# A change to a kernel

A Trainium2 kernel in Tile. Each change is traced through the code before it is run; then its result is given, and at the end why.

## The inputs

From the reference program:

~~~python
D_MODEL = 1024
BATCH = 1
SEQ = 512
DEPTH = 2
HEAD_DIM = 64
N_Q_HEADS = 8
N_KV_HEADS = 2
GQA_GROUP = N_Q_HEADS // N_KV_HEADS
WINDOW = 128
ROPE_THETA = 10000.0
RET_HEADS = 4
RET_QK_DIM = 128
RET_V_DIM = 2 * RET_QK_DIM
RET_CHUNK = 128
RET_THETA = 10000.0
D_FF = 4 * D_MODEL
EPS = 1e-6
ATT_Q = N_Q_HEADS * HEAD_DIM
ATT_KV = N_KV_HEADS * HEAD_DIM
RET_QK = RET_HEADS * RET_QK_DIM
RET_V = RET_HEADS * RET_V_DIM
SPLIT_SIZES = (ATT_Q, ATT_KV, ATT_KV, RET_QK, RET_QK, RET_V, RET_V, D_MODEL, D_MODEL)
W_IN = sum(SPLIT_SIZES)
SPLIT_POINTS = tuple(int(v) for v in np.cumsum(SPLIT_SIZES)[:-1])
kernel_name = "hybrid_swa_sink_retention_gated"
_drawn_inputs = setup_inputs
def setup_inputs(seed: int = 0) -> dict:
    key = jax.random.key(seed)
    ks = jax.random.split(key, 12)
    f32 = jnp.float32
    def nrm(k, shape, fan_in):
        return jax.random.normal(k, shape, f32) * (fan_in ** -0.5)
    return {
        "x": jax.random.normal(ks[0], (BATCH, SEQ, D_MODEL), f32),
        "g_mix": 1.0 + 0.05 * jax.random.normal(ks[1], (DEPTH, D_MODEL), f32),
        "w_in": nrm(ks[2], (DEPTH, D_MODEL, W_IN), D_MODEL),
        "sinks": 0.5 * jax.random.normal(ks[3], (DEPTH, N_Q_HEADS), f32),
        "w_a": nrm(ks[4], (DEPTH, ATT_Q, D_MODEL), ATT_Q),
        "w_b": nrm(ks[5], (DEPTH, RET_V, D_MODEL), RET_V),
        "w_out": nrm(ks[6], (DEPTH, D_MODEL, D_MODEL), D_MODEL),
        "g_mlp": 1.0 + 0.05 * jax.random.normal(ks[7], (DEPTH, D_MODEL), f32),
        "w_up": nrm(ks[8], (DEPTH, D_MODEL, D_FF), D_MODEL),
        "w_down": nrm(ks[9], (DEPTH, D_FF, D_MODEL), D_FF),
        "g_final": 1.0 + 0.05 * jax.random.normal(ks[10], (D_MODEL,), f32),
    }
def setup_inputs(seed=0):
    import zlib
    import numpy as np
    out = dict(_drawn_inputs(seed))
    spreads = {}
    factors = {'sinks': 7.584}
    for name, (base, spread) in spreads.items():
        noise = np.random.default_rng([zlib.crc32(name.encode()), seed]).standard_normal(out[name].shape)
        drawn = base * np.exp(spread * noise) if base else spread * noise
        out[name] = __import__('jax').numpy.asarray(drawn.astype(out[name].dtype))
    for name, factor in factors.items():
        out[name] = (out[name] * factor).astype(out[name].dtype)
    return out
~~~

## The kernel

This version passes the check below. Parts that the changes do not touch are left out, as marked.

~~~python
from contextlib import ExitStack
from functools import partial
import numpy as np
import concourse.bass as bass
import concourse.tile as tile
from concourse import mybir
from concourse._compat import with_exitstack
from concourse.masks import make_identity
F32 = mybir.dt.float32
F32R = mybir.dt.float32r
AF = mybir.ActivationFunctionType
ALU = mybir.AluOpType
# ... lines 13 to 16 left out
D = 1024
KD = D // P
DEPTH = 2
# ... lines 20 to 47 left out
PARKED = (("w_b", 0), ("w_b", 2), ("w_out", 6), ("w_up", 4), ("w_up", 6))
VALUES = (("w_in", 22), ("sum", 0), ("sum", 1), ("w_in", 24), ("sum", 2), ("sum", 3), ("w_in", 32))
H = T // 2
CROSSED = (0, 1, 4, 5, 2, 3, 6, 7)
def unit_order(last):
    def plain(name, *at):
        return [(name, i) for i in range(*at)]
    def pairs(src, *firsts):
        return [("pair", j, part, src) for j in firsts for part in range(4)]
    if last:
        order = plain("w_in", 22) + plain("w_a", 4)
        order += [("value", block, u) for block in range(len(VALUES)) for u in range(2)]
        order += plain("w_in", 26, 30) + plain("w_in", 34, 46)
    else:
        order = plain("w_in", 26) + plain("w_a", 4) + plain("w_in", 26, 46)
    order += pairs("w_b", 0, 2) + plain("w_b", 4, 8)
    order += plain("w_out", 2) + pairs("w_out", 2, 4, 6)
    for what, q, i in mlp_sequence():
        if what == "first":
            order += plain("w_up", 4)
        elif what == "pair":
            order += pairs("w_up", 8 * q + 2 * i)
        elif what == "down":
# ... lines 71 to 74 left out
def mlp_sequence():
    seq = [("first", 0, 0), ("pair", 0, 2), ("pair", 0, 3)]
    for q in range(3):
        for i in range(4):
            seq += [("down", q, i), ("pair", q + 1, i)]
    return seq + [("last", 3, 0)]
def wide(chunk):
    return FIRST_WIDE <= chunk < LAST_WIDE
# ... lines 83 to 103 left out
def decoder(ctx, tc, xT, x_first, w_in, w_a, w_b, w_out, w_up, w_down, tables, decay, band, triangles, g_last, out):
    nc = tc.nc
    weights = {"w_in": w_in, "w_a": w_a, "w_b": w_b, "w_out": w_out, "w_up": w_up, "w_down": w_down}
    const = ctx.enter_context(tc.tile_pool(name="const", bufs=1))
    wpool = ctx.enter_context(tc.tile_pool(name="wpool", bufs=3))
    tmp = ctx.enter_context(tc.tile_pool(name="tmp", bufs=6))
# ... lines 110 to 115 left out
    def temp(name="t"):
        return tmp.tile([P, T], F32, tag="t", name=name)
    def big(name, dtype=F32):
        return tmp.tile([P, 2, T], dtype, tag="big", name=name, bufs=7)
    def bank(pool, name):
        return pool.tile([P, T], F32, tag=pool.name, name=name)
    n_gain, n_sink = 2 * DEPTH * KD, DEPTH * N_Q
    little_x = const.tile([P, P + KD * T], F32, name="x")
# ... lines 124 to 128 left out
    slots = Slots([const.tile([P, 4, T], F32R, name=f"r{i}") for i in range(14)])
    spill, aside = (dram.tile([P, KD, T], F32, name=n) for n in ("spill", "aside"))
# ... lines 131 to 137 left out
        return wpool.tile([P, UNIT], F32, tag="raw", name="raw")
# ... lines 139 to 143 left out
    def load_until(n):
        while state["loaded"] < min(n, len(order)):
            i = state["loaded"]
            layer, name, j = order[i][:3]
            if name == "pair":
                load_part(i)
            elif name == "value":
# ... lines 151 to 160 left out
    AHEAD_VALUES = tuple(("w_in", k) for k in range(KD // 2))
    park = {at: dram.tile([P, 4, T], F32, name="park_%s_%d" % at) for at in PARKED + AHEAD_VALUES}
    def is_parked(i):
        return order[i][1] == "pair" and (order[i][4], order[i][2]) in park
    def load_part(i):
        layer, _, j, part, src = order[i]
        one, two = (weights[src][layer, j + a] for a in range(2))
# ... lines 168 to 179 left out
        elif part == 1:
            raws[i] = big("raw2").rearrange("p a t -> p (a t)")
            nc.sync.dma_start(raws[i][:, RIGHT], one[:, RIGHT])
    def load_value(i):
        layer, _, block, u = order[i]
        name, n = VALUES[block]
        raws[i] = raw_tile()
        if name == "w_in":
            nc.sync.dma_start(raws[i], w_in[layer, n + u])
        else:
            for j, side in enumerate((LEFT, RIGHT)):
                nc.sync.dma_start(raws[i][:, side], park["w_in", 2 * u + j][:, n, :])
    def raws_ahead(layer, src, j):
        two = [big("ahead").rearrange("p a t -> p (a t)") for _ in range(2)]
        if src == "w_in":
            at = (LEFT, RIGHT)[j % 2]
            for side, one, other in ((LEFT, 22, 32), (RIGHT, 24, 30)):
                nc.sync.dma_start(two[0][:, side], w_in[layer, one + j // 2][:, at])
                nc.sync.dma_start(two[1][:, side], w_in[layer, other + j // 2][:, at])
# ... lines 199 to 202 left out
    def sums_ahead(src, j, two):
        w1, w2 = two
        s1 = temp("ahead1")
        nc.vector.tensor_tensor(s1, w2[:, RIGHT], w2[:, LEFT], ALU.add)
# ... lines 207 to 211 left out
    def add_part(i):
        part = order[i][3]
        if part == 0:
            w2 = raws[i + 3]
            nc.vector.tensor_tensor(raws[i][:, RIGHT], w2[:, RIGHT], w2[:, LEFT], ALU.add)
        elif part == 1:
            w1 = raws[i - 1]
            nc.vector.tensor_tensor(raws[i][:, LEFT], w1[:, RIGHT], w1[:, LEFT], ALU.subtract)
        elif part == 2:
            raws[i] = big("raw3").rearrange("p a t -> p (a t)")
# ... lines 222 to 224 left out
    def split_until(n):
        while state["split"] < min(n, len(order)):
            i = state["split"]
            load_until(i + 3)
            paired = order[i][1] == "pair"
# ... lines 230 to 240 left out
                    wpool.tile([P, UNIT + P], F32R, tag=n, name=n)[:, a : a + UNIT] for n, a in zip(("hi", "lo"), first)
                )
            for at in (LEFT,) if paired and order[i][3] == 3 else halves(i):
                if i == 0 and at.start == 0:
                    nc.vector.tensor_copy(hi[:, at], raw[:, at])
                else:
                    nc.scalar.activation(hi[:, at], raw[:, at], AF.Copy)
# ... lines 248 to 263 left out
    nc.scalar.activation(eps, f32(ones)[:, 0:1], AF.Copy, scale=EPS)
    warm = bank(ps_aux, "warm")
    for _ in range(WARM):
# ... lines 267 to 284 left out
    def split(hi, lo, src, scale=None):
        if scale is None:
            nc.scalar.activation(hi, src, AF.Copy)
            nc.vector.tensor_tensor(lo, src, f32(hi), ALU.subtract)
        else:
            nc.scalar.activation(hi, src, AF.Copy, scale=scale)
            nc.vector.scalar_tensor_tensor(lo, src, scale, f32(hi), ALU.mult, ALU.subtract)
    xs, x_homes = [], []
    def new_input():
        x_homes[:] = [slots.four() for _ in range(KD // 2)]
        xs[:] = [(x_homes[k // 2][0][:, k % 2, :], x_homes[k // 2][0][:, 2 + k % 2, :]) for k in range(KD)]
# ... lines 296 to 313 left out
    def chunk(name, layer, moving, evacuate, rate=1.0):
        hi, lo = unit(name, layer)
        n = len(moving)
        ps = bank(ps_mm, "mm")
        pairs = [((hi[:, k * P : (k + 1) * P], lo[:, k * P : (k + 1) * P]), moving[k]) for k in range(n)]
        advance(rate)
        products(ps, pairs[: n // 2], True, False)
        advance(rate)
        products(ps, pairs[n // 2 :], False, True)
        evacuate(ps)
    def group(name, layer, moving, evacuates, meanwhile=None):
        banks = [bank(ps_mm, "mm") for _ in range(4)]
        for u in range(4):
            hi, lo = unit(name, layer)
            for j in range(2):
                k = 2 * u + j
                for c, ps in enumerate(banks):
                    cols = slice(j * T + c * P, j * T + (c + 1) * P)
                    products(ps, [((hi[:, cols], lo[:, cols]), moving[k])], k == 0, k == KD - 1)
# ... lines 333 to 338 left out
    def two_chunks(name, layer, moving, evacuates, meanwhile=None):
        banks = [bank(ps_mm, "mm") for _ in range(2)]
        for u in range(2):
            hi, lo = unit(name, layer)
            for j in range(4):
                k = 4 * u + j
                for c, ps in enumerate(banks):
                    cols = slice((2 * j + c) * P, (2 * j + c + 1) * P)
                    products(ps, [((hi[:, cols], lo[:, cols]), moving[k])], k == 0, k == KD - 1)
# ... lines 348 to 352 left out
    def square_sum(acc, src, first):
        if first:
            nc.scalar.activation(acc, src, AF.Square)
        else:
            sq = temp("sq")
            nc.scalar.activation(sq, src, AF.Square)
            nc.vector.tensor_tensor(acc, acc, sq, ALU.add)
    def sum_parts(acc, folded=True):
        sh = tmp.tile([P, T], F32R, tag="sh", name="sh", bufs=1)
        if folded:
            upper, lower = slice(0, P // 2), slice(P // 2, P)
            rest = temp("rest")[upper, :]
            nc.scalar.activation(rest, acc[lower, :], AF.Copy)
            nc.vector.tensor_tensor(rest, rest, acc[upper, :], ALU.add)
# ... lines 367 to 371 left out
    def inverse_rms_apart(both, n, dest):
# ... lines 373 to 375 left out
        own = temp("own")[:, :P]
# ... lines 377 to 383 left out
    def inverse_rms_halved(both, n, dest):
# ... lines 385 to 387 left out
        own = temp("own")[:, : T // 2]
# ... lines 389 to 392 left out
        for rows, cols in sides:
            for there, _ in sides:
                nc.scalar.activation(dest[there, cols], own[rows, :], AF.Copy)
# ... lines 396 to 402 left out
    def scaled_input(k, which):
        split(*xs[k], x[:, k, :], gain[:, which * KD + k : which * KD + k + 1])
    def squared_input(k, which):
        if k == 0:
            acc_of[which] = tmp.tile([P, T], F32, tag="acc", name="acc", bufs=1)
# ... lines 408 to 417 left out
    def turns(f):
        four = x[:, 4 * f : 4 * f + 4, :]
        two = []
        def turn(n):
            if f:
                two[:] = two[1:] or [both[:, i, :] for both in [big("turned")] for i in range(2)]
            new = two[0] if f else temp("turned")
# ... lines 425 to 431 left out
    def end(layer, uT):
        homes.extend(slots.four()[0] for _ in range(4))
        gains = [temp("gains") for _ in range(2)]
        for f in range(2):
            nc.sync.dma_start(gains[f], g_last[:, f * T : (f + 1) * T])
        two = [big("x0") for _ in range(2)]
        x0 = [two[b // 2][:, b % 2, :] for b in range(NB)]
        sums = [small.tile([P, 8], F32, tag="st", name="st") for _ in range(NB)]
# ... lines 440 to 449 left out
        banks = [bank(ps_mm, "mm") for _ in range(NB)]
        for u in range(4):
            weights = unit("w_down", layer)
            split_until(state["next"] + 2 + u)
            for j in range(2):
                k = 2 * u + j
                for b, ps in enumerate(banks):
                    multiply(ps, k, b, weights, k == 0, k == KD - 1)
        steps = [(b, at) for b in range(NB) for at in ((slice(0, T),) if b < NB - 1 else (slice(0, H), slice(H, T)))]
        def seeded(b, at):
            ps = bank(ps_mm, "mm")[:, : at.stop - at.start]
            nc.scalar.activation(by_rows(ps), by_tokens(1, b)[:, at.start // P : at.stop // P, :], AF.Copy)
            return ps
        units = [unit("w_down", layer) for _ in range(4)]
        ahead = seeded(*steps[0])
        for b, ps in enumerate(banks):
            so_far = sums[b][:, 0:1]
            nc.vector.tensor_tensor(by_rows(x0[b]), by_tokens(0, b), by_rows(ps), ALU.add)
            nc.scalar.activation(temp("sq"), x0[b], AF.Square, accum_out=so_far)
            nc.vector.tensor_scalar(so_far, so_far, 1.0 / D, EPS, ALU.mult, ALU.add)
            nc.vector.tensor_tensor(x0[b], x0[b], gains[0], ALU.mult)
        for i, (b, at) in enumerate(steps):
            ps = ahead
            if i + 1 < len(steps):
                ahead = seeded(*steps[i + 1])
            for k in range(KD):
# ... lines 476 to 478 left out
            nc.scalar.activation(temp("sq")[:, at], ps, AF.Square, accum_out=more)
            if at.start == 0:
                o = temp("o")
            nc.vector.tensor_tensor(o[:, at], ps, gains[1][:, at], ALU.mult)
            if at.stop < T:
                nc.vector.scalar_tensor_tensor(so_far, more, 1.0 / D, so_far, ALU.mult, ALU.add)
# ... lines 485 to 489 left out
            nc.scalar.activation(x0[b][:, first], x0[b][:, first], AF.Copy, scale=more)
# ... lines 491 to 494 left out
    to_load, to_sum = [(0, *at) for at in PARKED], []
    def load_ahead():
        if to_load:
            to_sum.append((*to_load[0][1:], raws_ahead(*to_load.pop(0))))
    def sum_ahead():
        if to_sum:
            with tc.issue_after(last_low[0]):
                sums_ahead(*to_sum.pop(0))
    def ahead():
        sum_ahead()
        load_ahead()
    def layer_body(layer):
        last_layer = layer == DEPTH - 1
# ... lines 508 to 515 left out
        def sum_input(by_form, b, ks):
            (b11, b12), (b21, b22) = ((t[:, :, :H], t[:, :, H:]) for t in b)
            f = [big("sums").rearrange("p a (b t) -> p (a b) t", t=H) for _ in range(2)]
# ... lines 519 to 528 left out
        def scaled_pair(ks, which):
            b = [big("xg") for _ in range(2)]
            for part, g in ((0, ks), (1, ks + 4)):
                for i in range(2):
                    col = which * KD + g + i
                    nc.scalar.activation(b[part][:, i, :], x[:, g + i, :], AF.Copy, scale=gain[:, col : col + 1])
# ... lines 535 to 541 left out
        def narrow_pair(pool, step, form, block, put):
# ... lines 543 to 547 left out
            b, a, e = (bank(pool, "mm")[:, :H] for _ in range(3))
            eu, z = temp("eu"), big("z")
            part = unit("pair", layer)
            multiply(a, part, True, block(0, 0))
            ins = nc.scalar.activation(b, a, AF.Copy).ins
            step(ins)
            multiply(e, part, False, form(0))
            ins = nc.scalar.activation(eu[:, :H], e, AF.Copy).ins
            step(ins)
            part = unit("pair", layer)
            multiply(b, part, True, form(1), False)
            ins = nc.scalar.activation(eu[:, H:], b, AF.Copy).ins
# ... lines 560 to 562 left out
            part = unit("pair", layer)
            multiply(b, part, True, form(2), False)
            ins = nc.vector.tensor_tensor(z[:, 1, SECOND], b, eu[:, :H], ALU.add).ins
            step(ins)
            multiply(e, part, False, block(1, 1), False)
            ins = nc.vector.tensor_tensor(z[:, 0, SECOND], e, eu[:, H:], ALU.add).ins
            step(ins)
            part = unit("pair", layer)
# ... lines 571 to 574 left out
        def scaled_tables(i):
            raw, t = big("rawtab"), big("tab")
# ... lines 577 to 579 left out
        def rotate(ps, tabs, early=False):
            a, b = temp("rot"), temp("rot2")
            nc.scalar.activation(b[0:64, :], ps[64:128, :], AF.Copy)
            nc.scalar.activation(b[64:128, :], ps[0:64, :], AF.Copy)
            if early:
                nc.scalar.activation(a, ps, AF.Copy)
            nc.vector.tensor_tensor(a, a if early else ps, tabs[0], ALU.mult)
            nc.vector.tensor_tensor(b, b, tabs[1], ALU.mult)
            nc.vector.tensor_tensor(a, a, b, ALU.add)
            return a
        q_t = [slots.four() for _ in range(2)]
# ... lines 591 to 598 left out
        def stats():
            rms_mix.finish()
            attn_tabs.extend(scaled_tables(0))
        def squares():
            for k in range(KD):
# ... lines 604 to 607 left out
        def rstd_columns():
            for b in range(NB):
                own = temp("sm")[:, :P]
                nc.vector.tensor_tensor_reduce(
                    own, rstd()[:, b * P : (b + 1) * P], ident, 1.0, 0.0, ALU.mult, ALU.add, rcol[:, b : b + 1]
# ... lines 613 to 617 left out
        def put_k(ps):
            r = rotate(ps, attn_tabs, layer == 0)
            lo = big("klo")[:, 0, :]
            for g in range(N_KV):
                nc.scalar.activation(kh[g], r, AF.Copy)
# ... lines 623 to 626 left out
        def put_v(ps):
            r = big("v")[:, 0, :]
            if layer == 0:
                nc.scalar.activation(r, ps, AF.Copy)
            nc.vector.tensor_tensor(r, r if layer == 0 else ps, rstd(), ALU.mult)
            v_box.append(r)
        def turn_v():
# ... lines 634 to 637 left out
            for g in range(N_KV):
# ... lines 639 to 643 left out
                nc.scalar.activation(high[:, :, own], src, AF.Copy)
        qlo = []
        def put_q(c):
            def put(ps):
                r = rotate(ps, attn_tabs, layer == 0 and c < 2)
                if c % 2 == 0:
                    qlo[:] = [big("qlo")]
                lo = qlo[0][:, c % 2, :]
                for g in range(N_KV):
                    nc.scalar.activation(q_s[g][:, c, :], r, AF.Copy)
# ... lines 654 to 657 left out
        all_of(group(
            "w_in",
            layer,
            xs,
# ... lines 662 to 664 left out
        chunk("w_in", layer, xs, put_q(2))
        chunk("w_in", layer, xs, put_q(3))
        turn_v()
        a_t = [slots.four() for _ in range(2)]
        a_h, a_l = a_t[0][0], a_t[1][0]
        def attention():
            p_t = [slots.four() for _ in range(2)]
# ... lines 672 to 692 left out
            def weighted(n):
                at = slice(n * P, (n + 1) * P)
                both = big("whole")
                rest, whole = both[:, 0, :], both[:, 1, :]
                for g in range(N_KV):
# ... lines 698 to 706 left out
                    nc.scalar.activation(rest[own, :], po[other, :], AF.Copy)
                    nc.vector.tensor_tensor(whole[own, :], po[own, :], rest[own, :], ALU.add)
                split(a_h[:, :, at], a_l[:, :, at], whole.rearrange("p (c q) -> p c q", q=P))
            for n in range(NB):
# ... lines 711 to 713 left out
                for c in range(4):
# ... lines 715 to 725 left out
                    if c % 2 == 0:
                        two = big("sm")
                    sm = two[:, c % 2, :]
                    if n == 0:
                        low = temp("low")[:, : 2 * P].rearrange("p (g k) -> p g k", g=2)
                        own = mask[:, P:].unsqueeze(1).broadcast_to([P, 2, P])
                        four = ps.rearrange("p (g a k) -> p g a k", g=2, a=2)
                        nc.vector.tensor_tensor(low, four[:, :, 1, :], own, ALU.add)
# ... lines 734 to 736 left out
                    for g in range(N_KV):
                        nc.vector.tensor_tensor_reduce(
# ... lines 739 to 743 left out
                            ALU.add,
# ... lines 745 to 753 left out
                    nc.vector.tensor_tensor(rc, su, es, ALU.add)
                    nc.vector.reciprocal(rc, rc)
                    if n > 0:
                        nc.vector.tensor_tensor(s3[:, :, :P], s3[:, :, :P], s3[:, :, P:], ALU.add)
# ... lines 758 to 769 left out
            while pend:
                transposed(*pend.pop(0))
                yield
            weighted(NB - 1)
            for t in q_t + p_t:
                slots.give(*t[1])
            slots.give(*k_s, *v_s)
        last_exp = []
        background.append(attention())
        def gate(dest):
            def put(ps):
                nc.vector.tensor_tensor(dest, ps, rstd(), ALU.mult)
                nc.scalar.activation(dest, dest, AF.Sigmoid)
            return put
        mixed = [x[:, c, :] for c in range(KD)]
        def put_gate(c):
            def put(ps):
                nc.vector.tensor_tensor(mixed[c], ps, rstd(), ALU.mult)
            return put
        for c in range(KD):
            chunk("w_in", layer, xs, put_gate(c), PACE)
        rq, rk = {}, {}
        ret_tabs = []
        def put_ret(box, h):
            def put(ps):
                if not ret_tabs:
                    ret_tabs.extend(scaled_tables(1))
                hi, lo = slots.one(), slots.one()
                split(view(hi), view(lo), rotate(ps, ret_tabs))
                box[h] = (hi, lo)
            return put
        def qk(h, rate=1.0, between=lambda: None):
            chunk("w_in", layer, xs, put_ret(rk, h), rate)
            between()
            chunk("w_in", layer, xs, put_ret(rq, h), rate)
        rv = {}
        def values(pair, between=lambda: None):
            banks = [bank(ps_mm, "rv") for _ in range(NB)]
            for u in range(4):
                hi, lo = unit("w_in", layer)
                for j in range(2):
                    k = 2 * u + j
                    cols = slice(j * T, (j + 1) * T)
                    for b, ps in enumerate(banks):
                        at = slice(b * P, (b + 1) * P)
                        products(
                            ps, [(tuple(m[:, at] for m in xs[k]), (hi[:, cols], lo[:, cols]))], k == 0, k == KD - 1
                        )
                    advance()
                if u == 0:
                    between()
            for b, ps in enumerate(banks):
                hi, lo = slots.one(), slots.one()
                split(view(hi), view(lo), ps, rcol[:, b : b + 1])
                rv[pair, b] = (hi, lo)
        def raw_forms(by_form, ks):
            b = [big("xr") for _ in range(2)]
            for part, g in ((0, ks), (1, ks + 4)):
                nc.sync.dma_start(b[part], spill[:, g : g + 2, :])
                for i in range(2):
                    col = g_mix * KD + g + i
                    nc.scalar.activation(b[part][:, i, :], b[part][:, i, :], AF.Copy, scale=gain[:, col : col + 1])
# ... lines 832 to 838 stand in the diff
                rv[pair, n] = (hi, lo)
            def multiply(two, moving, start):
                for u in range(2):
                    hi, lo = unit("value", layer)
                    for i in range(2):
                        k, cols = 2 * u + i, slice(i * T, (i + 1) * T)
                        for j, ps in enumerate(two):
                            m = moving[k][:, :, j * P : (j + 1) * P]
                            pair = ((m[:, 0, :], m[:, 1, :]), (hi[:, cols], lo[:, cols]))
# ... lines 848 to 874 stand in the diff
                if i % 2 == 0:
                    two = rg_tiles[i // 2] = big("z")
                    rg[i], rg_next[i + 1] = two[:, 0, :], two[:, 1, :]
                else:
                    rg[i] = rg_next.pop(i)
                nc.vector.tensor_tensor(rg[i], ps, rstd(), ALU.mult)
                if i >= 4:
                    silu(i)
            return put
        def silu(i):
            nc.scalar.activation(rg[i], rg[i], AF.Silu)
        ret = {}
        def at(both, part, j):
            if j == NB - 1:
                return view(both[0][2])[:, T // 2 + part * P : T // 2 + (part + 1) * P]
            return view(both[part][j])[:, : T - j * P]
        class Head:
            def __init__(self, h):
                self.h = h
            def scores(self, js):
                h = self.h
                if js[0] == 0:
                    self.dm = tmp.tile([P, T], F32, tag="acc", name="dm", bufs=1)
                    nc.sync.dma_start(self.dm, decay[:, h, :])
                    self.s = [[slots.one() for _ in range(3)] for _ in range(2)]
                (qh_, ql_), (kh_, kl_) = ([view(s) for s in box[h]] for box in (rq, rk))
                for j in js:
                    n = T - j * P
                    ps = bank(ps_aux, "ret")
                    rows = slice(j * P, (j + 1) * P)
                    s = temp("s")
                    (tile_h, at_h), (tile_l, at_l) = rq[h]
                    if j == NB - 1 and tile_h is tile_l and at_l > at_h:
                        both = tile_h[:, at_h : at_l + 1 : at_l - at_h, j * P :]
                        nc.tensor.matmul(ps[:, : 2 * P], kh_[:, rows], both, start=True, stop=True)
                        nc.tensor.matmul(
                            ps[:, :P], kl_[:, rows], qh_[:, j * P :], start=False, stop=True, skip_group_check=True
                        )
                        nc.scalar.activation(s[:, :P], ps[:, P : 2 * P], AF.Copy)
                        nc.vector.tensor_tensor(s[:, :P], s[:, :P], ps[:, :P], ALU.add)
                        nc.vector.tensor_tensor(s[:, :P], s[:, :P], self.dm[:, :P], ALU.mult)
                    else:
                        pairs = [((kh_[:, rows], kl_[:, rows]), (qh_[:, j * P :], ql_[:, j * P :]))]
                        products(ps[:, :n], pairs, True, True)
                        nc.vector.tensor_tensor(s[:, :n], ps[:, :n], self.dm[:, :n], ALU.mult)
                    split(at(self.s, 0, j), at(self.s, 1, j), s[:, :n])
                if js[-1] == NB - 1:
                    slots.give(*rq.pop(h), *rk.pop(h))
                    self.rr, self.sq = [], []
            def outputs(self, e):
                h = self.h
                ps = bank(ps_aux, "r")
                cols = slice((h % 2) * RET_V + e * P, (h % 2) * RET_V + (e + 1) * P)
                for j in range(NB):
                    vhi, vlo = (view(s) for s in rv[h // 2, j])
                    parts = [at(self.s, part, j) for part in range(2)]
                    if j < NB - 1:
                        products(ps[:, j * P :], [((vhi[:, cols], vlo[:, cols]), parts)], j == 0, j == NB - 2)
                last = bank(ps_aux, "last")
                both = view(self.s[0][2])[:, T // 2 :]
                nc.tensor.matmul(last[:, : 2 * P], vhi[:, cols], both, start=True, stop=True)
                nc.tensor.matmul(last[:, :P], vlo[:, cols], both[:, :P], start=False, stop=True, skip_group_check=True)
                if e == 0:
                    self.both = big("rr")
                r = self.both[:, e, :]
                nc.scalar.activation(r, ps, AF.Copy)
                for a in range(2):
                    nc.vector.tensor_tensor(r[:, T - P :], r[:, T - P :], last[:, a * P : (a + 1) * P], ALU.add)
                q = temp("sq")
                nc.scalar.activation(q, r, AF.Square)
                self.rr.append(r)
                self.sq.append(q)
                if e == 1:
                    slots.give(*self.s[0], *self.s[1])
                    if h % 2:
                        for j in range(NB):
                            slots.give(*rv.pop((h // 2, j)))
                    nc.vector.tensor_tensor(q, self.sq[0], q, ALU.add)
                    self.parts = sum_parts(q)
            def norm(self):
                self.inv = temp("inv")
                (inverse_rms if self.h == 3 else inverse_rms_apart)(self.parts, RET_V, self.inv)
            def finish(self):
                h = self.h
                for e in range(2):
                    z = rg.pop(2 * h + e)
                    nc.vector.tensor_tensor(z, z, self.inv, ALU.mult)
                    nc.vector.tensor_tensor(z, self.rr[e], z, ALU.mult)
                    hi, lo = slots.one(), slots.one()
                    split(view(hi), view(lo), z)
                    ret[2 * h + e] = (hi, lo)
        def retention(pair):
            two = [Head(2 * pair), Head(2 * pair + 1)]
            for head in two:
                for js in ((0, 1), (2, 3)):
                    head.scores(js)
                    yield
            two[0].outputs(0)
            yield
            two[0].outputs(1)
            yield
            two[1].outputs(0)
            yield
            yield
            two[0].norm()
            yield
            two[1].outputs(1)
            yield
            yield
            yield
            two[1].norm()
            yield
            yield
            while 4 * pair + 3 not in rg:
                yield
            for head in two:
                head.finish()
                yield
            for i in (pair, pair + 2):
                homes_r[i] = forms_home()
                by_form_r[i] = homes_r[i][1]
            sum_input(by_form_r, [rg_tiles[2 * pair], rg_tiles[2 * pair + 1]], 2 * pair)
        homes_r, by_form_r = [None] * 4, [None] * 4
        qk(0, PACE)
        for i in range(4):
            chunk("w_in", layer, xs, put_rg(i), PACE)
        load_ahead()
        load_ahead()
        drain()
        rstd_columns()
        with tc.issue_after(last_exp[0]):
            for hs in (slice(0, T // 2), slice(T // 2, T)):
                nc.scalar.activation(x[:, :, hs], x[:, :, hs], AF.Sigmoid)
            for i in range(4):
                silu(i)
# ... lines 1010 to 1018 stand in the diff
        aT = [(a_h[:, c, :], a_l[:, c, :]) for c in range(4)]
        for u in range(4):
            hi, lo = unit("w_a", layer)
            for j in range(2):
                c = 2 * u + j
                ps = bank(ps_mm, "mm")
                pairs = []
                for k in range(4):
                    cols = slice(k * 256 + j * P, k * 256 + (j + 1) * P)
# ... lines 1028 to 1035 stand in the diff
            all_values(form_of(by_form_v))
# ... lines 1037 to 1044 stand in the diff
            qk(3)
            values(1)
# ... lines 1047 to 1053 stand in the diff
                if c % 2 == 0:
                    fresh[:] = [big("gb")]
                gate(fresh[0][:, c % 2, :])(ps)
                if c % 2:
# ... lines 1058 to 1064 stand in the diff
            c = len(gates)
            two = big("gate")
            nc.sync.dma_start(two, aside[:, c : c + 2, :])
            gate_tiles.append(two)
            gates.extend(two[:, j, :] for j in range(2))
        ms = {}
        def split_mixed(c, m):
            hi, lo = slots.one(), slots.one()
            split(view(hi), view(lo), m)
            ms[CROSSED[c]] = (hi, lo)
        def put_mixed(c):
            def put(ps):
                m = gates[c]
                nc.vector.tensor_tensor(m, ps, m, ALU.mult)
                nc.vector.tensor_tensor(m, m, mixed[CROSSED[c]], ALU.add)
                split_mixed(c, m)
            return put
        rT = [tuple(view(s) for s in ret[k]) for k in range(KD)]
        delayed = []
        def delayed_step():
            turn = iter(range(6))
            def step(ins):
                now = next(turn)
                if now in (2, 4) and delayed:
                    with tc.issue_after(ins):
                        delayed.pop(0)()
            return step
        def mixed_pair(c):
            gate_tile()
            two, own = gate_tiles[c // 2], CROSSED[c]
            def put(i, at, src, z):
                return nc.vector.tensor_tensor(two[:, i, at], two[:, i, at], src, ALU.mult)
            narrow_pair(ps_aux if c == 0 else ps_mm, delayed_step(), form_of(by_form_r), block_r, put)
            nc.vector.tensor_tensor(two, two, x[:, own : own + 2, :], ALU.add)
            delayed.extend(partial(split_mixed, c + i, gates[c + i]) for i in range(2))
        def block_r(half, tokens):
            at = slice(tokens * H, tokens * H + H)
            return [tuple(m[:, at] for m in rT[CROSSED[k]]) for k in range(4 * half, 4 * half + 4)]
        for c in (0, 2):
            mixed_pair(c)
        all_of(delayed)
        delayed.clear()
        for t, _ in homes_r:
            slots.give(*t[1])
        homes_m = [forms_home(), None, forms_home(), None]
        by_form_m = [h and h[1] for h in homes_m]
        sum_input(by_form_m, gate_tiles[:2], 0)
        for c in range(4, KD):
            if c % 2 == 0:
                gate_tile()
            chunk("w_b", layer, rT, put_mixed(c))
        for k in range(KD):
            slots.give(*ret.pop(k))
        homes_m[1::2] = [forms_home() for _ in range(2)]
        by_form_m[:] = [h[1] for h in homes_m]
        sum_input(by_form_m, gate_tiles[2:], 2)
        source = xT if layer == 0 else spill
        for c in range(KD):
            nc.sync.dma_start(x[:, c, :], source[:, c, :])
        new_input()
        def next_input(c):
            scaled_input(c, g_mlp)
            squared_input(c, g_mlp)
        def put_x(c):
            def put(ps):
                nc.vector.tensor_tensor(x[:, c, :], x[:, c, :], ps, ALU.add)
                delayed.append(partial(next_input, c))
            return put
        def add_to_x(c):
            def put(i, at, src, z):
                own = x[:, c + i, at] if isinstance(i, int) else x[:, c : c + 2, at]
                return nc.vector.tensor_tensor(own, own, src, ALU.add)
            return put
        mT = [tuple(view(s) for s in ms[k]) for k in range(KD)]
# ... lines 1139 to 1142 left out
        for c in range(2, KD, 2):
            pool = ps_mm if c == 4 else ps_aux
            narrow_pair(pool, delayed_step(), form_of(by_form_m), block_m, add_to_x(c))
            delayed.extend(partial(next_input, c + i) for i in range(2))
        all_of(delayed)
        for k in range(KD):
            slots.give(*ms.pop(k))
        for t, _ in homes_m:
# ... lines 1151 to 1156 left out
        homes_x = [forms_home() for _ in range(4)]
        by_form = [h[1] for h in homes_x]
        form = form_of(by_form)
        up = [[] for _ in range(4)]
        up_slots = [[] for _ in range(4)]
        def put_up(ps):
            t = temp("up")
# ... lines 1164 to 1168 left out
            up_slots[0].extend((hi, lo))
        def up_home():
# ... lines 1171 to 1173 left out
            return big("uhi", F32R), big("ulo", F32R), []
        def wide_pair(first, close, pool, step):
# ... lines 1176 to 1183 left out
            def join(dest, ps):
                side = temp("side")[:, :H]
                nc.scalar.activation(side, ps[:, H:], AF.Copy)
                nc.vector.tensor_tensor(dest, ps[:, :H], side, ALU.add)
            def join_copied(dest, ps, u):
                nc.vector.tensor_tensor(u[:, :H], u[:, :H], u[:, H:], ALU.add)
                nc.vector.tensor_tensor(u[:, :H], u[:, :H], ps[:, H:], ALU.add)
                nc.vector.tensor_tensor(dest, ps[:, :H], u[:, :H], ALU.add)
            b, a, e = (bank(pool, "mm") for _ in range(3))
            eu, bu, z = temp("eu"), temp("bu"), big("z")
            part = unit("pair", layer)
            multiply(a, part, True, block(0, 0))
            if first:
                nc.tensor.matmul(b, part[0][:, :P], xs[0][0], start=True, stop=True)
            ins = nc.vector.tensor_copy(b, a).ins if close else nc.scalar.activation(b, a, AF.Copy).ins
            step(ins)
            multiply(e, part, False, form(0))
            ins = nc.scalar.activation(eu, e, AF.Copy).ins
            step(ins)
            part = unit("pair", layer)
            multiply(b, part, True, form(1), False)
            ins = nc.scalar.activation(bu, b, AF.Copy).ins
            step(ins)
            multiply(a, part, False, block(1, 0), False)
            join(z[:, 0, :H], a)
            step(ins)
            part = unit("pair", layer)
            multiply(b, part, True, form(2), False)
            join_copied(z[:, 1, H:], b, eu)
            step(ins)
            multiply(e, part, False, block(1, 1), False)
            join_copied(z[:, 0, H:], e, bu)
            step(ins)
            part = unit("pair", layer)
            multiply(b, part, True, form(3), False)
            for half in (1, 0):
                at = slice(half * H, half * H + H)
                if half == 0:
                    join(z[:, 1, at], b)
                factor = rms_mlp.value[:, at].unsqueeze(1).broadcast_to([P, 2, H])
                nc.vector.scalar_tensor_tensor(z[:, :, at], z[:, :, at], 0.0, factor, ALU.max, ALU.mult)
            return z
        def pair(q, i, late):
            c = 8 * q + 2 * i
            pool = ps_aux if i % 2 == 0 else ps_mm
            turn = iter(range(7))
            def step(ins):
                now = next(turn)
                while late and now == BETWEEN[4 - len(late)]:
                    with tc.issue_after(ins), tc.issue_after(last_low[0]):
                        late.pop(0)()
            z = wide_pair(c == FIRST_WIDE + 2, i == 0 and q > 1, pool, step) if wide(c) else narrow_pair(pool, step, form, block, positive)
            all_of(late)
            late.clear()
            hi, lo, own = up_home()
            for i in range(2):
                nc.scalar.activation(z[:, i, :], z[:, i, :], AF.Square)
                split(hi[:, i, :], lo[:, i, :], z[:, i, :])
                up[q].append((hi[:, i, :], lo[:, i, :]))
            up_slots[q].extend(own)
        def put_down(c, last=False):
            def put(ps):
                nc.vector.tensor_tensor(x[:, c, :], x[:, c, :], ps, ALU.add)
                if last:
                    scaled_input(c, g_mix + 2)
                    squared_input(c, g_mix + 2)
                    nc.sync.dma_start(spill[:, c, :], x[:, c, :])
            return put
        def first_hooks():
            def at1():
                rms_mlp.finish()
                sum_input(by_form, scaled_pair(2, g_mlp), 2)
# ... lines 1256 to 1262 stand in the diff
            elif what == "pair":
                pair(q, i, late)
                if (q, i) == (3, 3):
                    old_input()
                    for t, _ in homes_x:
                        slots.give(*t[1])
            elif what == "down":
                if (layer, q, i) == (DEPTH - 1, 2, 2):
                    turning = turns(0)
# ... lines 1272 to 1281 stand in the diff
                new_input()
                load_ahead()
# ... lines 1284 to 1290 stand in the diff
    split_until(1)
    for u in (2, 3):
        for k in (2 * u - 3, 2 * u - 2):
            scaled_input(k, 0)
        split_until(u)
    for k in range(5, KD):
        scaled_input(k, 0)
    for layer in range(DEPTH):
        layer_body(layer)
def _by_chunk(w, cols):
    return w[:, cols].reshape(-1, P, len(cols)).transpose(1, 0, 2)
def _units_group(w, cols):
    t = _by_chunk(w, cols)
    return [t[:, 2 * u : 2 * u + 2].reshape(P, UNIT) for u in range(4)]
def _units_twos(w):
    units = []
    for i in range(0, w.shape[1], 2 * P):
        t = _by_chunk(w, np.arange(i, i + 2 * P))
        units += [t[:, 4 * u : 4 * u + 4].reshape(P, UNIT) for u in range(2)]
    return units
def _units_chunks(w, cols):
    n = UNIT // (w.shape[0] // P)
    return [_by_chunk(w, cols[i : i + n]).reshape(P, UNIT) for i in range(0, len(cols), n)]
def _w_in_units(w):
    r = np.arange
    heads_q = [
        np.concatenate([O_Q + (4 * g + c) * HEAD_DIM + 32 * s + r(32) for s in range(2) for g in range(2)])
        for c in range(4)
    ]
    head_k = np.concatenate([O_K + g * HEAD_DIM + 32 * s + r(32) for s in range(2) for g in range(2)])
    head_v = O_V + r(P)
    def pairs(o, h):
        return np.concatenate([o + h * RET_QK + 2 * r(64) + s for s in range(2)])
    def qk(h):
        return _units_chunks(w, pairs(O_RK, h)) + _units_chunks(w, pairs(O_RQ, h))
    units = _units_group(w, np.concatenate([head_k, head_v, heads_q[0], heads_q[1]]))
    units += _units_chunks(w, heads_q[2]) + _units_chunks(w, heads_q[3])
    units += _units_chunks(w, O_GA + r(D))
    units += qk(0)
    units += _units_chunks(w, O_RG + r(T))
    units += qk(1)
    units += _units_group(w, O_RV + r(T))
    units += qk(2) + qk(3)
    units += _units_group(w, O_RV + T + r(T))
    units += _units_chunks(w, O_RG + T + r(T))
    units += _units_chunks(w, O_GB + _crossed(r(D)))
    return units
def _crossed(cols):
    return cols.reshape(KD, P)[list(CROSSED)].reshape(-1)
def _swapped(u):
    return np.concatenate([u[:, UNIT // 2 :], u[:, : UNIT // 2]], 1)
def _out_units(w):
    r = np.arange
    units = _units_twos(w[_crossed(r(D))][:, : 2 * P])
    return units + [_swapped(u) if i % 2 else u for i, u in enumerate(_units_chunks(w, 2 * P + r(D - 2 * P)))]
def _ret_units(w):
    cols = _crossed(np.arange(D))
    paired = _units_chunks(w[cols], cols[:T])
    return [_swapped(u) if i % 2 else u for i, u in enumerate(paired)] + _units_chunks(w, cols[T:])
def _up_units(w):
    units = _units_group(w, np.arange(T))
# ... lines 1352 to 1354 left out
def _down_units(w, last):
    units = []
    for q in range(4):
# ... lines 1358 to 1360 left out
        elif last:
# ... lines 1362 to 1386 left out
    before = np.arange(P)[None, :] < np.arange(P)[:, None]
    triangles = np.concatenate([before, ~before], 1).astype(np.uint8)
    return rotary, decay, band, triangles
def _laid_out(x, g_mix, w_in, sinks, w_a, w_b, w_out, g_mlp, w_up, w_down, g_final):
# ... lines 1391 to 1393 left out
    g_mix, w_in, g_mlp, w_up = (m[:, turned] for m in (g_mix, w_in, g_mlp, w_up))
# ... lines 1395 to 1401 left out
    xT = np.ascontiguousarray(x[0].T.reshape(KD, P, T).transpose(1, 0, 2))
    gains = gains.reshape(-1, P).T
    sinks = np.broadcast_to(sinks[:, heads].reshape(1, -1), (P, DEPTH * N_Q))
    return {
        "xT": xT,
        "x_first": np.concatenate([sinks, gains, xT[:, 0, :]], 1),
        "w_in": _stack(w_in, _w_in_units),
# ... lines 1409 to 1434 left out
~~~

## The check

Each version is built for the chip and then run in the instruction-level simulator with its race detector on. The run must end, and the outputs must be finite and agree with the reference within bounds. A version can fail by a data race, a semaphore race, a deadlock, NaN or inf, wrong values, a read of memory that it has not written, or a refusal by the build. The simulator fills memory that was never written with NaN and refuses most reads of bytes that still belong to an earlier tile. Tile gives a tile its slot at its first write; tiles of one tag take their slots in the order in which the code first writes them, while other ready work may be reordered; a deadlock over slots is found when the kernel is built.

## Change 1, to the kernel above

~~~diff
--- before.py
+++ after.py
@@ -832,7 +832,7 @@
             sum_input(by_form, b, ks)
         def all_values(form):
             a, (e, b) = [bank(ps_aux, "rv") for _ in range(2)], [[bank(p, "rv") for p in (q, ps_mm)] for q in (ps_aux, ps_mm)]
-            eu, bu = big("eu"), big("bu")
+            eu, bu = [[temp("kept") for _ in range(2)] for _ in range(2)]
             def keep_values(pair, n, src):
                 hi, lo = slots.one(), slots.one()
                 split(view(hi), view(lo), src, rcol[:, n : n + 1])
@@ -848,27 +848,31 @@
                             products(ps, [pair], start and k == 0, k == 3, not start)
             def add_up(pair, two, kept):
                 for j in range(2):
-                    nc.vector.tensor_tensor(kept[:, j, :], two[j], kept[:, j, :], ALU.add)
-                    keep_values(pair, 2 + j, kept[:, j, :])
+                    nc.vector.tensor_tensor(kept[j], two[j], kept[j], ALU.add)
+                    keep_values(pair, 2 + j, kept[j])
             multiply(a, block(0, 0), True)
             for j in range(2):
                 nc.scalar.activation(b[j], a[j], AF.Copy)
+            ahead()
             multiply(e, form(0), True)
             for j in range(2):
-                nc.scalar.activation(eu[:, j, :], e[j], AF.Copy)
+                nc.scalar.activation(eu[j], e[j], AF.Copy)
             multiply(b, form(1), False)
             for j in range(2):
-                nc.scalar.activation(bu[:, j, :], b[j], AF.Copy)
+                nc.scalar.activation(bu[j], b[j], AF.Copy)
+            ahead()
             multiply(a, block(1, 0), False)
             for j in range(2):
                 keep_values(0, j, a[j])
             multiply(b, form(2), False)
             add_up(1, b, eu)
+            ahead()
             multiply(e, block(1, 1), False)
             add_up(0, e, bu)
             multiply(b, form(3), False)
             for j in range(2):
                 keep_values(1, j, b[j])
+            ahead()
         rg, rg_next, rg_tiles = {}, {}, {}
         def put_rg(i):
             def put(ps):
@@ -1010,9 +1014,7 @@
         if last_layer:
             homes_v = [forms_home() for _ in range(4)]
             by_form_v = [h[1] for h in homes_v]
-            raw_forms(by_form_v, 0)
-            qk(1)
-            raw_forms(by_form_v, 2)
+            qk(1, between=lambda: raw_forms(by_form_v, 0))
         else:
             qk(1, between=ahead)
             values(0, ahead)
@@ -1028,8 +1030,11 @@
                     pairs.append(((hi[:, cols], lo[:, cols]), aT[k]))
                 products(ps, pairs, True, True)
                 nc.vector.tensor_tensor(mixed[c], mixed[c], ps, ALU.mult)
-            if u != 2:
-                ahead()
+            if not last_layer:
+                if u != 2:
+                    ahead()
+            elif u == 0:
+                raw_forms(by_form_v, 2)
         for t in a_t:
             slots.give(*t[1])
         if last_layer:
@@ -1037,8 +1042,8 @@
             for t, _ in homes_v:
                 slots.give(*t[1])
             background.append(retention(0))
-            qk(2, 1.25)
-            qk(3, 1.25)
+            qk(2, 1.7)
+            qk(3, 1.7)
         else:
             background.append(retention(0))
             qk(2)
@@ -1047,7 +1052,7 @@
             drain()
         background.append(retention(1))
         for i in range(4, 8):
-            chunk("w_in", layer, xs, put_rg(i), 1.25)
+            chunk("w_in", layer, xs, put_rg(i), 1.7 if last_layer else 1.25)
         gates, gate_tiles, fresh = [], [], []
         def put_aside(c):
             def put(ps):
@@ -1058,7 +1063,7 @@
                     nc.sync.dma_start(aside[:, c - 1 : c + 1, :], fresh[0])
             return put
         for c in range(KD):
-            chunk("w_in", layer, xs, put_aside(c), 1.25)
+            chunk("w_in", layer, xs, put_aside(c), 1.7 if last_layer else 1.25)
         drain()
         old_input()
         def gate_tile():
@@ -1256,7 +1261,7 @@
             return {0: lambda: (rms_mlp.prepare(), sum_input(by_form, scaled_pair(0, g_mlp), 0)), 1: at1}
         turning = []
         if not last_layer:
-            to_load.extend((layer + 1, *at) for at in (*PARKED[2:], *PARKED[:2], *AHEAD_VALUES))
+            to_load.extend((layer + 1, *at) for at in (*PARKED[:2], *AHEAD_VALUES, *PARKED[2:]))
         for what, q, i in mlp_sequence():
             if what == "first":
                 late = group("w_up", layer, xs, [put_up] * 4, first_hooks())
@@ -1272,10 +1277,6 @@
                 two_chunks("w_down", layer, up[q], [put_down(2 * i), put_down(2 * i + 1)], turning)
                 if i == 3:
                     slots.give(*up_slots[q])
-                if not last_layer and q == 0:
-                    sum_ahead()
-                    if i < 3:
-                        load_ahead()
             elif layer == DEPTH - 1:
                 end(layer, up[q])
             else:
@@ -1284,7 +1285,7 @@
                 all_of(group("w_down", layer, up[q], [put_down(c, True) for c in range(4)], {0: ahead, 2: ahead}))
                 for c in range(4, KD):
                     chunk("w_down", layer, up[q], put_down(c, True))
-                    ahead()
+                    (ahead if c < KD - 1 else sum_ahead)()
                 slots.give(*up_slots[q])
     new_input()
     scaled_input(0, 0)
~~~

### Trace

**1. Hunks in order.**
- `eu, bu`: two tiles of tag `big` become four `temp("kept")` tiles of tag `t` (6 slots).
- `add_up` and the copies index those lists. Four `ahead()` calls go into `all_values`.
- Last layer: `raw_forms(by_form_v, 0)` moves inside `qk(1)`, between its rk and rq chunks. `raw_forms(by_form_v, 2)` moves into the `w_a` loop at `u == 0`, and that loop's `ahead()` becomes layer 0 only.
- Pacing goes from 1.25 to 1.7 in the last layer, and `put_aside` and `put_rg` are paced to match.
- `to_load` becomes `PARKED[:2]`, `AHEAD_VALUES`, `PARKED[2:]`.
- The q == 0 `sum_ahead`/`load_ahead` calls in the MLP go. The last chunk of layer 0 only sums.

**2. Operands of the new `kept` tiles.** `temp` gives `[P, T]` F32, the shape of the old `eu[:, j, :]`. `nc.scalar.activation(eu[j], e[j], AF.Copy)` reads a PSUM bank and writes SBUF. `tensor_tensor(kept[j], two[j], kept[j], ALU.add)` has one PSUM input and one SBUF input, within the one-PSUM-input limit in the Trainium skill's PSUM page. Every `kept` tile is written before `add_up` reads it.

**3. Is every parked tile filled before it is read?** At the end of layer 0 the nine entries are w_b 0, w_b 2, w_in 0 to 3, w_out 6, w_up 4, w_up 6.
- `load_ahead()` after `new_input()` loads w_b 0.
- Hook 0 sums w_b 0 and loads w_b 2. Hook 2 sums w_b 2 and loads w_in 0.
- c = 4 sums w_in 0 and loads w_in 1. c = 5 and c = 6 continue the same way, ending with w_in 3 loaded.
- c = 7 sums w_in 3.

So `park["w_in", 0..3]` and both w_b parks are written before layer 1, whose `value` units come after 22 `w_in` and four `w_a` units. `to_sum` is empty and three entries remain: w_out 6, w_up 4, w_up 6.

**4. When are those three loaded?** Layer 1 runs the common lines after `put_rg(0..3)`:
`load_ahead()`
`load_ahead()`
They stand outside any `if last_layer`. In the version before the change `to_load` was already empty here: 3 loads in q == 0, 1 after `new_input`, 2 in the hooks and 3 in the chunks make 9. These calls then did nothing in layer 1. They now load w_out 6 and w_up 4, and each `raws_ahead` writes `two = [big("ahead")... for _ in range(2)]`. Four `big` tiles are taken.

The next summing call in layer 1 is the first `ahead()` of `all_values`, because `qk(1)` no longer sums there and the `w_a` loop's `ahead` is layer 0 only. In `all_values` the sums run in order: w_out 6 at call 1 (which loads w_up 6), w_up 4 at call 2, w_up 6 at call 3, nothing at call 4. All three precede the w_out and w_up reads, so the data would be right if the slots allow it.

**5. Slots of tag `big` at `raw_forms(by_form_v, 0)`.** The helper `big` passes `bufs=7`. Live at that point:
- `rg_tiles[0]` and `rg_tiles[1]`, written by `put_rg(0..3)` and last read by `sum_input(by_form_r, [rg_tiles[...]])` in `retention(0)`, which is appended after `all_values`: 2.
- the `tab` tile of `scaled_tables(1)`, kept in `ret_tabs` for `rotate` through `qk(3)`: 1. The return line of `scaled_tables` is left out, but `rotate` reads `tabs[0]` and `tabs[1]`, which fit its two halves.
- the four `ahead` tiles: 4.

The total is 7 of 7. Before the change it was 3, and `raw_forms` fitted with four more.

**6. What `raw_forms` asks for.** It writes `b = [big("xr") for _ in range(2)]`, and `sum_input` then makes `f = [big("sums")... for _ in range(2)]` from `b`. That is up to four further slots. They must come from `ahead` tiles, since `rg_tiles` and `tab` outlive `all_values`.

**7. Can the sums run early and free them?** The sum of w_out 6 writes no printed `big` tile. It stands after `multiply(a, block(0, 0), True)` and its copies, and that block uses raw inputs, not forms. With reordering it may go first and release two slots. Those go to the two `xr` tiles, which come first in tag order. The `sums` tiles then need the two slots of w_up 4.

**8. Can the sum of w_up 4 run before form(0)?** It belongs to the second `ahead()`, and it writes `s1 = temp("ahead1")` of tag `t`. The same tag now holds `kept`. First writes of one tag keep code order, so `s1` comes after `eu[0]` and `eu[1]`. Those are written by `activation(eu[j], e[j], AF.Copy)`, which needs `multiply(e, form(0), True)`, which reads `by_form_v`. `by_form_v` is what `sum_input` produces through `f`.

The chain closes: `f` waits for w_up 4's slots; they are released by its sum; its temp waits for `eu`; `eu` waits for the form(0) products; those wait for `f`. `issue_after(last_low[0])` probably adds a second tie through later weight splits, but the engine of `last_low` is left out and the cycle does not need it.

**9. Could `f` do with fewer slots?** Lines 519 to 528 are left out. If `f[0]` could be finished and freed before `f[1]` is written, one more slot would suffice, but with seven held and two freed to `xr` there is none. Both `xr` tiles feed the sums, since `b11, b12` and `b21, b22` come from the two. If `tab` were not held, one slot would be spare and the outcome would hang on the unseen lines.

**10. Is the same load harmless in layer 0?** There `qk(1, between=ahead)` sums directly after the two loads, with no `xr` or `sums` between, so slots come back. That does not carry over to layer 1.

**11. Remaining places.** Temps in `all_values`: four `kept` and two more slots; the printed `s1` fits, the rest of `sums_ahead` is left out. The pacing changes only move generator steps, and the whole paced stretch of the last layer still ends in `drain()`. The reuse of `park` for layer 1 follows layer 0's reads in program order, and Tile tracks that dependence.

**12. Weighing.** Data, operands and park order hold. The `big` tag does not: two formerly idle `load_ahead()` calls hold four tiles across `raw_forms`, and the release of the second pair depends on its result. The forecast is a slot deadlock found at the build, with some doubt from the left-out lines of `sum_input` and `scaled_tables`.

Verdict before the run: it deadlocks (chance of passing: 14 in 100).

### Result

The version deadlocked.

~~~text
DeadlockException: Deadlock detected!
Tile dm_8551 (needed by I-8552, InstDMACopy from kernel.py::902) is waiting for a slot of tag 'acc' of pool 'tmp' (bufs=1); all of that tag's slots are held by dm_8504.
Tile hi_8255 (needed by I-8257, InstActivation from kernel.py::247) is waiting for a slot of tag 'hi' (without tag= or offset=, a tile's tag is its name) of pool 'wpool' (bufs=3); all of that tag's slots are held by hi_8185, hi_8204, hi_8237.
Tile raw_8273 (needed by I-8274, InstDMACopy from kernel.py::191) is waiting for a slot of tag 'raw' (without tag= or offset=, a tile's tag is its name) of pool 'wpool' (bufs=3); all of that tag's slots are held by raw_8201, raw_8235, raw_8253.
Tile sums_7966 (needed by I-7968, InstTensorTensor from kernel.py::523) is waiting for a slot of tag 'big' of pool 'tmp' (bufs=7); all of that tag's slots are held by ahead_7900, ahead_7901, tab_7629, xr_7958, xr_7959, z_7797, z_7862.
If the tiles on a line above must be live at the same time, raise bufs= for their tag or give some of them another tag.
  line 1431, in kernel: with tile.TileContext(nc, schedule_with_timeline_sim=True) as tc:
~~~

## Trying a fix

Steps 4 to 8 found it. `sums_7966` lacks one of `big`'s 7 slots: `z_7797`, `z_7862`, `tab_7629`, `xr_7958`, `xr_7959`, and w_up 4's `ahead_7900`, `ahead_7901`. The two unguarded `load_ahead()` calls must stay in layer 0; the four calls in `all_values` serve three entries.

~~~diff
--- before.py
+++ after.py
@@ -1003,6 +1003,7 @@
         for i in range(4):
             chunk("w_in", layer, xs, put_rg(i), PACE)
-        load_ahead()
-        load_ahead()
+        if not last_layer:
+            load_ahead()
+            load_ahead()
         drain()
         rstd_columns()
~~~

In layer 1 `raw_forms` again meets three held `big` tiles, so two `xr` and two `sums` fit in seven. The calls in `all_values` then load w_out 6, sum it and load w_up 4, sum that and load w_up 6, and sum the last. Four `kept` tiles leave two slots of tag `t`; a wait there should end when `add_up` releases `eu`. The left-out lines of `sums_ahead` and the 1.7 pacing leave doubt, but passing is likelier. Chance of passing: 80 in 100.

The patched version passed the check.

The run confirms the guard for the simulated check only; the patched version was not run on a chip. It cures the fault and gives up no changed line: both calls found `to_load` empty in layer 1 before. "must stay in layer 0" is too strong, since earlier sums might also free the slots. That the held pair is w_up 4's is inferred. The doubt over `sums_ahead` rests on left-out lines; no run tests 1.7 alone.

## Why change 1 failed

The rule comes from the message and the setting: a tile takes its slot at its first write, in code order within a tag, so a tile waits for good when the release of a slot it needs depends on its own result.

Before the change the three loads at q == 0 in the MLP and the six that followed, up to the chunk c = 6 at the end of layer 0, emptied `to_load`, so the two bare calls in layer 1 took no slot.

On a chip. The build stops while the instructions are being ordered, so no program exists and nothing reaches a chip.

The trace in hindsight. The forecast was right, by the true cause. Steps 4 to 8 decided it: 2 `z`, 1 `tab` and 4 `ahead` make 7, and the message shows the same total once the `xr` pair has replaced one `ahead` pair. One remark in step 4 is wrong: it says that `qk(1)` "no longer sums there", but in the last layer `qk(1)` had no `between` before the change either, so it did not sum there; the step's conclusion stands. The message settles step 5's doubt, since a `tab` tile is held. It settles step 9 too: no `sums` tile holds a slot, so even the first one waits. It leaves open which tie held the second sum, since no line names tag `t`; step 8's claim that the cycle "does not need" the `last_low` edge is untested. Steps 5, 8 and 9 touched left-out lines and said so; step 7's "raw inputs" rests on `block`, whose definition is left out, and did not say so. The patched version's pass bears out step 4: without the two loads in layer 1 the deadlock is gone.

To carry over. When a change reorders a prefetch list or removes some of its calls, recount how many entries remain at every other call site, and check that the tag has slots for the tiles loaded there together with the next tiles of that tag, or that enough of the loaded tiles can be released without the result of those next tiles.
